# A change to a kernel

A Trainium2 kernel in raw Bass. Each change is traced through the code before it is run; then its result is given, and at the end why.

## The inputs

From the reference program:

~~~python
D_MODEL = 2048
BATCH = 1
SEQ = 256
DEPTH = 1
HEAD_DIM = 128
N_MIX_HEADS = D_MODEL // HEAD_DIM
A_HEADS = N_MIX_HEADS // 4
B_HEADS = (N_MIX_HEADS - A_HEADS) // 2
C_HEADS = N_MIX_HEADS - A_HEADS - B_HEADS
A_DK = HEAD_DIM
A_DV = HEAD_DIM
A_W = A_HEADS * A_DK
B_W = B_HEADS * HEAD_DIM
C_W = C_HEADS * HEAD_DIM
MIX_W = A_W + B_W + C_W
IN_SPLITS = [A_W, A_W, A_W, A_W, B_W, B_W, B_W, B_HEADS, C_W, C_W, C_W]
IN_COLS = sum(IN_SPLITS)
A_CHUNK = 64
B_Q_BLOCK = 128
C_BLOCK = 256
C_TOPK = 3
C_Q_BLOCK = 64
D_FF = 5632
CONV_W = 3
PLE_DIM = 256
EPS = 1e-6
TINY = 1e-30
NEG = -1e30
MIX_WIDTH = D_MODEL
BLOCK = 128
SWA_HEADS = 16
SWA_KV_HEADS = 2
SWA_HEAD_DIM = 64
SWA_GROUP = SWA_HEADS // SWA_KV_HEADS
WINDOW = 128
REL_BUCKETS = 32
REL_MAX_DIST = 128
MLA_HEADS = 8
MLA_Q_RANK = 384
MLA_KV_RANK = 128
MLA_NOPE_DIM = 128
MLA_ROPE_DIM = 64
MLA_V_DIM = 128
MLA_QK_DIM = MLA_NOPE_DIM + MLA_ROPE_DIM
ROPE_THETA = 10000.0
D_FF_2 = 4 * D_MODEL
OFF_SWA_Q = 0
def setup_inputs(seed=0):
    out = dict(first_inputs(seed))
    for name, value in second_inputs(seed + 1).items():
        if name != "x":
            out[name + "_2"] = value
    return out
def setup_inputs(seed=0):
    import zlib
    import numpy as np
    out = dict(_drawn_inputs(seed))
    spreads = {}
    factors = {'attn_norm': 3.946,
     'fox_bf': 4.395,
     'hgrn_onorm': 8.0,
     'fox_qnorm': 8.0,
     'fox_knorm': 8.0,
     'moba_qnorm': 8.0,
     'moba_knorm': 8.0,
     'ffn_norm': 4.233,
     'conv_b': 8.0,
     'ple_norm': 64.0,
     'b_mod_2': 5.096,
     'attn_norm_g_2': 8.0,
     'swa_sinks_2': 200.0,
     'rel_bias_2': 12.301,
     'mla_q_norm_g_2': 31.587,
     'mla_kv_norm_g_2': 38.469,
     'mlp_norm_g_2': 22.836,
     'final_norm_g_2': 21.845}
    for name, (base, spread) in spreads.items():
        noise = np.random.default_rng([zlib.crc32(name.encode()), seed]).standard_normal(out[name].shape)
        drawn = base * np.exp(spread * noise) if base else spread * noise
        out[name] = __import__('jax').numpy.asarray(drawn.astype(out[name].dtype))
    for name, factor in factors.items():
        out[name] = (out[name] * factor).astype(out[name].dtype)
    return out
~~~

## The kernel

This version passes the check below. Parts that the changes do not touch are left out, as marked.

~~~python
from contextlib import ExitStack
import numpy as np
import concourse.bass as bass
from concourse import mybir
F32 = mybir.dt.float32
F32R = mybir.dt.float32r
ACT = mybir.ActivationFunctionType
ALU = mybir.AluOpType
AX = mybir.AxisListType
P = 128
T = 256
DM = 2048
KB = DM // P
EPS = 1e-6
TINY = 1e-30
NEG = -1e30
HD = 128
A_H, B_H, C_H = 4, 6, 6
D_FF = 5632
D_FF2 = 8192
SWA_H, SWA_D, SWA_KV = 16, 64, 2
MLA_H, MLA_N, MLA_R = 8, 128, 64
MLA_QR, MLA_KVR = 384, 128
REL = 32
LVL = [1, 2, 4, 8, 16, 32, 64]
LN_SPLIT = 2.0 ** -40
SLOPES = [float(np.float32(2.0) ** np.float32(-8.0 * (i + 1) / C_H)) for i in range(C_H)]
CH = 8
NC1 = D_FF // (CH * P)
CH_LAST = D_FF // P - CH * NC1
NC2 = D_FF2 // (CH * P)
U_A, U_B, U_C = 16, 19, 18
U_OUT = 8
U_FFN1 = 3 * D_FF // P
# ... lines 35 to 40 stand in the diff
HS = 4
LOOK = 3
NMOD = 2 * 6 * KB
MOD_SLOTS = 2
COLS = {}
_n = 0
for _name, _k in (("attn", 16), ("ffn", 16), ("ple", 16), ("attn2", 16), ("mlp2", 16), ("final", 16),
                  ("fq", 1), ("fk", 1), ("mq", 1), ("mk", 1), ("onorm", 1), ("lb", 4),
                  ("qn", 3), ("kvn", 1), ("bf", 1), ("sink", 16), ("eps", 1), ("bmod", 96), ("conv", 4 * (D_FF // P))):
    COLS[_name] = (_n, _k)
    _n += _k
NPAR = _n
HROWS = 32 + 2 * B_H
def stages(*names):
    return {n: i + 1 for i, n in enumerate(names)}
class Counts:
    def __init__(self, eng, **start):
        self.eng, self.n, self.i, self.per = eng, dict(start), None, {}
    def val(self, name, value):
        step = self.per.get(name, 0)
        return value + self.i * step if step else value
    def loop(self, times, body, **per):
        before = dict(self.n)
        with self.eng.Fori(0, times) as i:
            self.i, self.per = i, per
            body()
        up = {k: self.n[k] - before[k] for k in self.n}
        assert all(up[k] == per.get(k, 0) for k in up), (up, per)
        self.i, self.per = None, {}
        for k in up:
            self.n[k] = before[k] + times * up[k]
H_EXP, H_REC, H_KEY, H_LNIN, H_LN, H_SCAN, H_SIGQ, H_SILUQ = 10, (12, 14), 16, 18, 19, 20, 22, 24
H_V, H_LV, H_STEP, H_GATE = 26, 26, 4, 36
H_END = H_LV + H_STEP * (len(LVL) + 1)
def timed(*events):
    return stages(*[n for _, n in sorted(events, key=lambda e: e[0])])
HA = timed((H_EXP, "exp_nf"), (H_EXP, "lb_exp"), (H_LN, "ln"), (H_SIGQ, "sig_q"), (H_V + 1, "vtok"),
           *[(H_LV + H_STEP * n + 1, f"exp{m}") for n, m in enumerate(LVL + [128])], (H_GATE, "sig_g"),
           (H_END, "at01"), (H_END + 1, "sq"), (H_END + 2, "rms"))
HV = timed((H_EXP, "lb_d"), (H_LNIN, "ln_in"), (H_SCAN, "w_free_q"), (H_SILUQ, "silu_q"),
           *[(H_LV + H_STEP * n + d, f"{w}{m}") for n, m in enumerate(LVL + [128]) for d, w in ((0, "dec"), (1, "kq"))],
           (H_GATE + 1, "silu_g"), (H_END + 2, "rstd"), (H_END + 3, "done"))
HP = timed((H_V, "vT"), *[(H_LV + H_STEP * n, f"lvl{m}") for n, m in enumerate([0] + LVL + [128])],
           (H_END + 1, "o"), (H_END + 2, "var"), (H_END + 3, "rstd"))
def build(nc, a):
    ctx = ExitStack()
    with ctx:
        base = [16512]
        def at(name, shape, off_kb, dt=F32):
            return nc.alloc_sbuf_tensor_at(name, shape, dt, offset=base[0] + int(off_kb * 1024))
        def sem(name):
            return ctx.enter_context(nc.semaphore(name))
        raw = at("raw", [P, RAW, 2048], 0)
        wh = at("wh", [P, HS, 1024], 32, F32R)
        wl = at("wl", [P, HS, 1024], 48, F32R)
        modraw = at("modraw", [P, MOD_SLOTS, 1024], 64)
        cb = at("cb", [P, 2048], 72)
        tbias = at("tbias", [P, SWA_H, T], 112)
# ... lines 99 to 110 left out
        lat = at("lat", [P, 28, T], 148)
# ... lines 112 to 173 left out
        rel_dram = nc.dram_tensor("rel_rows", [SWA_H, 384], F32, kind="Internal").ap()
        c_dram = nc.dram_tensor("c_silu", [KB, P], F32, kind="Internal").ap()
        s_raw = [sem(f"raw_loaded{i}") for i in range(RAW)]
        s_round, s_split, s_used, s_evac = map(sem, ("hi_rounded", "lo_ready", "half_used", "block_taken"))
# ... lines 178 to 216 left out
        for name, nu, nb in (("A", U_A, 16), ("B", U_B, 19), ("C", U_C, 18), ("out", U_OUT, 16), ("outb", U_OUT, 16),
                             ("ffn1", U_FFN1 - KB // 4, 2 * (D_FF // P) + KB * NC1), ("plep", U_PLEP, 8),
                             ("down1", KB // 4, KB), ("pleg", U_PLEG, 16),
                             ("in2", U_IN2, U_IN2), ("uq", U_UQ, 6), ("ukv", U_UKV, 8),
# ... lines 221 to 223 left out
            b0 += nb
# ... lines 225 to 239 left out
            if kind == "eight":
                return [(h, [(t, t) for t in range(8)], True, True)]
            if kind == "quad":
                return [(2 * h + b, [(4 * b + k, k) for k in range(4)], True, True) for b in range(2)]
            raise ValueError(kind)
        NBLK = {"full": 1, "eight": 2, "quad": 4}
        XPAIR = [xs[:, k, :, :] for k in range(KB)]
        XFFN = XPAIR[0:8] + [xc[:, k, :, :] for k in range(8)]
        XP = [px[:, k, :, :] for k in range(2)]
        XD = [xd[:, k, :, :] for k in range(KB)]
        XOF = {"attn": XPAIR, "ffn": XFFN, "ple": XPAIR, "attn2": XD, "mlp2": XD}
        XLAT = [xlat[:, k, :, :] for k in range(4)]
        XMIX = {"out": [xm[:, k, :, :] for k in range(KB // 2)] + XPAIR[8:16], "out2": XPAIR[8:16] + XPAIR[0:8]}
        SCALED = {"B": U_A, "C": U_A + U_B, "out": U_A + U_B + U_C,
                  "pleg": U_A + U_B + U_C + 2 * (D_FF // P)}
        SCALED["in2"] = SCALED["pleg"] + U_PLEG
        SCALED["ffn2"] = SCALED["in2"] + U_IN2
        hpairs = lambda buf, n=CH: [buf[:, j, :, :] for j in range(n)]
        FIRST_BLOCKS, ENTRY_SUMS = 4, (4, 6)
        MOD_UNIT = 5
        JOB_LAG = 3
        LEVELS = LVL + [128]
        FOX_V, FOX_J, MOBA_N = 8, 13, 2 * U_C - 8
        MOBA_V = {30: 0, 34: 1}
        MIX_AT = 29
        MOBA_J = 1
        REL_AT, VT_AT, LAT, SWA_EARLY, SWA_J = 24, 8, 19, 6, 8
        MLA_J = 2
        SQ_EIGHT, SQ_QUAD, SQ_PLE = 5, 3, 10
        SUM_EIGHT, SUM_QUAD, SUM_PLE = (9, 13), (7,), (14, 22, 30)
        def share(n, i, first, end):
            i, m = i - first, end - first
            return range(n * i // m, n * (i + 1) // m) if 0 <= i < m else ()
        normed_in = lambda u: share(KB, u, 3, 14)
        LATE_MODS = 18
        POOL_MODS = NMOD - LATE_MODS
        fox_steps = lambda i: share(B_H + JOB_LAG, i, FOX_J, MOBA_N)
        moba_steps = lambda i: share(C_H + JOB_LAG, i, MOBA_J, 2 * U_OUT - 1)
        SWA_STEP = [SWA_J + 2 * s if s < SWA_EARLY else LAT + 2 + s - SWA_EARLY for s in range(SWA_H + JOB_LAG)]
        swa_steps = lambda i: [s for s, at_half in enumerate(SWA_STEP) if at_half == i]
        mla_steps = lambda i: share(MLA_H + JOB_LAG, i, MLA_J, 2 * U_OUT - 1)
        out_taken = lambda steps, i: [j - JOB_LAG for j in steps(i) if j >= JOB_LAG]
        qt = lambda t: slice(t * P, (t + 1) * P)
        into = lambda j, n: strip[:, 2 * B_H - 1 - j:2 * B_H - 1 - j + n]
        into2 = lambda j: strip2[:, 2 * B_H - 1 - j:2 * B_H - 1 - j + HROWS]
        spread2 = lambda j: pick[:, j:j + 1].to_broadcast([HROWS, P])
        spread = lambda j, n: ident[0:n, j:j + 1].to_broadcast([n, P])
        part = lambda t: slice(P * t, P * (2 * t + 1))
        keys = lambda t: P * (t + 1)
        def fox_job(h):
            sel = ident[0:B_H, h:h + 1]
            return dict(scores=lambda t: [(sec[:, S0 + h, qt(t)], sec[:, S0 + B_H + h, 0:keys(t)]),
                                          (sel.to_broadcast([B_H, P]), fnp[:, 1, 0:keys(t)])],
                        bias=causal, scale=1.0, slope=None, sink=None, row=lambda t: fqt[:, B_H * t + h:B_H * t + h + 1],
                        v=[vt[:, q, h * P:(h + 1) * P] for q in range(2)], rows=slice(0, P), out=mix[:, A_H + h, :])
        def moba_job(h):
            return dict(scores=lambda t: [(sec[:, S1 + h, qt(t)], sec[:, S1 + C_H + h, 0:keys(t)])],
                        bias=dist, scale=None, slope=SLOPES[h], sink=None,
# ... lines 298 to 307 stand in the diff
            r = slice(SWA_D * (h % 2), SWA_D * (h % 2) + SWA_D)
            kv = h % SWA_KV
            return dict(scores=lambda t: [(sec2[r, SWA_Q[h // 2], qt(t)], sec2[r, SWA_K, 0:keys(t)])],
                        bias=tbias[:, h, ::-1], scale=SWA_D ** -0.5, slope=None, sink=col("sink", h),
                        v=[vt[:, 0, q * P + kv * SWA_D:q * P + (kv + 1) * SWA_D] for q in range(2)],
                        rows=r, out=mix[r, h // 2, :])
        def mla_job(h):
            r = slice(MLA_R * (h % 2), MLA_R * (h % 2) + MLA_R)
            return dict(scores=lambda t: [(lat[:, QN + h, qt(t)], lat[:, KN + h, 0:keys(t)]),
                                          (lat[r, QR + h // 2, qt(t)], sec2[r, KR, 0:keys(t)])],
                        bias=causal, scale=(MLA_N + MLA_R) ** -0.5, slope=None, sink=None,
                        v=[vt[:, q, h * P:(h + 1) * P] for q in range(2)], rows=slice(0, P), out=mix[:, 8 + h, :])
        @block.sync
        def _(sp):
            def load_x(g):
                sp.dma_start(x[:, 4 * g:4 * g + 4, :], a["x"][:, 4 * g:4 * g + 4, :]).then_inc(s_x[g], 16)
            sp.dma_start(par[:, :], a["par"]).then_inc(s_par, 16)
            load_x(0)
            sp.dma_start(raw[:, 0, 0:1024], a["w"][0, :, 0:1024]).then_inc(s_w0, 16)
            load_x(1)
            sp.dma_start(raw[:, 0, 1024:2048], a["w"][0, :, 1024:2048]).then_inc(s_raw[0], 16)
            sp.dma_start(raw[:, 1, 0:1024], a["w"][1, :, 0:1024]).then_inc(s_w2, 16)
            sp.dma_start(raw[:, 1, 1024:2048], a["w"][1, :, 1024:2048]).then_inc(s_raw[1], 16)
            load_x(2)
            load_x(3)
            for u in range(2, RAW):
                sp.dma_start(raw[:, u, :], a["w"][u, :, :]).then_inc(s_raw[u], 16)
            for dst, src in ((ident[:, :], a["ident"]), (dist[:, :], a["dist"]), (causal[:, :], a["causal"])):
                sp.dma_start(dst, src).then_inc(s_const, 16)
            sp.dma_start(hmask[:, :, :], a["hmask"]).then_inc(s_hm, 16)
            rounds, rest = divmod(UNITS - RAW, RAW)
            with sp.Fori(0, rounds) as i:
                for r in range(RAW):
                    sp.wait_ge(s_split, i * (2 * RAW) + 2 * r + 2)
                    sp.dma_start(raw[:, r:r + 1, :],
                                 a["w"][bass.ds(i * RAW + (RAW + r), 1), :, :].rearrange("a p n -> p a n")
                                 ).then_inc(s_raw[r], 16)
            for r in range(rest):
                u = RAW * (rounds + 1) + r
                sp.wait_ge(s_split, 2 * (u - RAW) + 2)
                sp.dma_start(raw[:, r, :], a["w"][u, :, :]).then_inc(s_raw[r], 16)
            for q in range(4):
                sp.wait_ge(s_fin, q + 1)
                sp.dma_start(a["out"][:, 4 * q:4 * q + 4, :], y[:, 4 * q:4 * q + 4, :]).then_inc(s_out, 16)
            sp.wait_ge(s_out, 64)
        @block.gpsimd
        def _(pool):
            pool.dma_start(crow[:, :], a["c"]).then_inc(s_c, 16)
            pool.wait_ge(s_raw[1], 16)
            for n in range(MOD_SLOTS):
                pool.dma_start(modraw[:, n, :], a["wmod"][n, :, :]).then_inc(s_modl[n], 16)
            pool.wait_ge(s_crow, 1)
            pool.dma_start(c_dram, crow[:, :]).then_inc(s_cw, 16)
            pool.wait_ge(s_cw, 16)
            pool.dma_start(cb[:, :], bass.AP(tensor=c_dram.tensor, offset=0, ap=[[0, P], [1, KB * P]])).then_inc(s_cb, 16)
            with pool.Fori(0, POOL_MODS // MOD_SLOTS - 1) as i:
                for n in range(MOD_SLOTS):
                    pool.wait_ge(s_modu, i * MOD_SLOTS + n + 1)
# ... lines 366 to 380 left out
            for g in range(4):
                src = bass.AP(tensor=rel_dram.tensor, offset=g * 4 * 384, ap=[[1, P], [384, 4], [1, T]])
                pool.dma_start(tbias[:, 4 * g:4 * g + 4, :], src).then_inc(s_rb, 16)
# ... lines 384 to 389 left out
        def _(pe):
            c = Counts(pe, h=0, b=0, hp=0)
            def unit(kind, src, xwait=None, between=None, joined=False):
                for half in range(2):
# ... lines 394 to 398 left out
                    for bi, tiles, first, last in gemm_blocks(kind, half):
                        if first and b + bi >= 4:
                            pe.wait_ge(s_evac, c.val("b", b + bi - 3))
                        out = PS[(b + bi) % 4]
                        for n, (t, k) in enumerate(tiles):
# ... lines 404 to 407 left out
                            xh, xl, pair = src[k][:, 0, :], src[k][:, 1, :], src[k].rearrange("p a t -> p (a t)")
# ... lines 409 to 426 left out
            def early_sums(n, i, at):
                if i in at:
                    square_sums(n, at.index(i))
# ... lines 430 to 523 left out
            def first_blocks():
                for h in range(2 * FIRST_BLOCKS):
                    q, t = divmod(h, FIRST_BLOCKS)
                    if h in ENTRY_SUMS:
                        g = 2 * ENTRY_SUMS.index(h)
# ... lines 529 to 605 left out
            def eights(name, src, between, n):
                for u in range(U_OUT):
                    unit("eight", src[0:8], XS[name] if u == 0 else None, lambda q: between(2 * u + q))
                for u in range(U_OUT):
                    unit("eight", src[8:16], XS[name] + 8 if u == 0 else None,
                         lambda q: early_sums(n, 2 * u + q, SUM_EIGHT))
            eights("mix", XMIX["out"], moba, N_FFN)
            def down(buf):
                c.n["hp"] += CH
                pe.wait_ge(s_h, c.val("hp", c.n["hp"]))
                for _ in range(KB // 2):
                    unit("eight", hpairs(buf))
            def ups(src, n=CH, name=None, late_sums=None, joined=False):
                for j in range(n):
                    unit("full", src, XS[name] if name and j == 0 else None, joined=joined)
# ... lines 621 to 625 left out
            for _ in range(NC1 - 1):
# ... lines 627 to 633 left out
            for _ in range(2 * U_PLEP):
                hh, b = c.n["h"], c.n["b"]
                pe.wait_ge(s_split, hh + 1)
                for q in range(2):
                    pe.wait_ge(s_evac, b + q - 3)
# ... lines 639 to 641 left out
                            w = slice((4 * q + 2 * r + k) * P, (4 * q + 2 * r + k + 1) * P)
                            hi, lo = wh[:, hh % HS, w], wl[:, hh % HS, w]
                            nc.tensor.matmul(out, hi, XP[k][:, 0, :], start=k == 0, stop=False)
                            nc.tensor.matmul(out, hi, XP[k][:, 1, :], start=False, stop=False)
                            m = nc.tensor.matmul(out, lo, XP[k][:, 0, :], start=False, stop=k == 1)
                m.then_inc(s_used, 1)
                c.n["h"] += 1
                c.n["b"] += 2
            pe.wait_ge(s_h, CH * NC1 + CH_LAST)
            c.n["hp"] += CH_LAST
            for u in range(KB // 4):
                unit("quad", hpairs(hs, CH_LAST), between=lambda q: early_sums(N_PLE, 2 * u + q, SUM_QUAD), joined=True)
            def pleg(i):
                early_sums(N_ATTN2, i, SUM_PLE)
                if i == REL_AT:
                    pe.wait_ge(s_rl, 32)
                    nc.tensor.matmul(PS[5][0:SWA_H, 0:384], relb[:, :], oneh[:, :], start=True, stop=True).then_inc(s_rp, 1)
            for u in range(U_PLEG):
                unit("full", XPAIR, XS["ple"] if u == 0 else None, lambda q: pleg(2 * u + q))
                for g in ((1, 2), (3,))[u] if u < 2 else ():
                    square_sums(N_PLE, g)
            def swa(i):
                if i == 4:
                    square_sums(N_ATTN2, 3)
                if i == VT_AT:
                    pe.wait_ge(s_rr, 1)
                    pe.wait_ge(s_evac, FIRST["in2"][1] + SWA_V + 1)
                    for t in range(2):
                        m = nc.tensor.transpose(PS[7][:, qt(t)], sec2[:, SWA_V, qt(t)], ident[:, :])
                    m.then_inc(s_vT, 1)
                if i == LAT + 1:
                    pe.wait_ge(s_hsq, 13)
                    pe.wait_ge(s_oe, J_SWA + SWA_EARLY - JOB_LAG)
                    for k in range(3):
                        m = nc.tensor.matmul(PS[7][:, 0:T], ones[:, :], hsq4[:, k, :], start=k == 0, stop=k == 2)
                    m.then_inc(s_hss, 1)
                    nc.tensor.matmul(PS[7][:, T:2 * T], ones[:, :], hsq4[:, 3, :], start=True, stop=True).then_inc(s_hss, 1)
                for j in swa_steps(i):
                    if j == JOB_LAG:
                        pe.wait_ge(s_vt, 7)
                    if j == SWA_EARLY:
                        pe.wait_ge(s_hrms, 4)
                    if j % 2 == 0 and j < SWA_H:
                        pe.wait_ge(s_evac, FIRST["in2"][1] + SWA_Q[j // 2] + 1)
                    job_step(J_SWA, swa_job, SWA_H, j)
            pe.wait_ge(s_sh, 2)
            for u in range(U_IN2):
                unit("full", XD, XS["attn2"] if u == 0 else None, lambda q: swa(2 * u + q), True)
            pe.wait_ge(s_cl, 3)
            for n in range(2 * (U_UQ + U_UKV)):
                swa(2 * U_IN2 + n)
                r = n - ROPE_AT
                if 0 <= r < len(ROPE):
                    if r == 0:
                        pe.wait_ge(s_cs, 32)
                        pe.wait_ge(s_lg, J_MLA)
                    if r >= 2:
# ... lines 699 to 711 stand in the diff
                            t = (2 * q + r) * len(src) + k
                            hi, lo = wh[:, hh % HS, t * P:(t + 1) * P], wl[:, hh % HS, t * P:(t + 1) * P]
                            nc.tensor.matmul(out, hi, pair[:, 0, :], start=k == 0, stop=False)
                            nc.tensor.matmul(out, hi, pair[:, 1, :], start=False, stop=False)
                            m = nc.tensor.matmul(out, lo, pair[:, 0, :], start=False, stop=k == len(src) - 1)
                m.then_inc(s_used, 1)
                c.n["h"] += 1
                c.n["b"] += nb
            def mla(i):
                if i == 0:
                    pe.wait_ge(s_evac, FIRST["out2"][1])
                    pe.wait_ge(s_oe, J_MLA)
                if i < MLA_H // 2:
                    v_transposes(7, lat[:, VN:VN + MLA_H, :], i)
                for j in mla_steps(i):
                    if j == 0:
                        pe.wait_ge(s_kvr, len(ROPE))
                    job_step(J_MLA, mla_job, MLA_H, j)
            eights("mix2", XMIX["out2"], mla, N_MLP2)
            pe.wait_ge(s_sh, 4)
            ups(XD, name="mlp2", late_sums=N_MLP2, joined=True)
            ups(XD, joined=True)
            pe.wait_ge(s_xs, XS["mlp2n"] + KB)
            for _ in range(NC2 // 2 - 1):
                for q in range(2):
                    down(hs2[q])
                    ups(XPAIR)
            down(hs2[0])
            c.n["hp"] += CH
            pe.wait_ge(s_h, c.n["hp"])
            def token_sums(src, first, last):
                for t in range(2):
                    m = nc.tensor.matmul(PS[4 + t][:, 0:1], src[:, qt(t)], ones[:, 0:1], start=first, stop=last)
                m.then_inc(s_ssq, 1)
            def final_sums(i):
                if i in SUM_EIGHT:
                    g = SUM_EIGHT.index(i)
                    pe.wait_ge(s_sqs, 4 * N_FINAL + g + 1)
                    token_sums(sqs[:, g, :], g == 0, False)
            for u in range(KB // 2):
                unit("eight", hpairs(hs2[1]), between=lambda q: final_sums(2 * u + q))
            assert c.n["h"] == 2 * UNITS and c.n["b"] == FIRST["end"][1]
            pe.wait_ge(s_sqs, 4 * N_FINAL + 3)
            token_sums(sqs[:, 2, :], False, False)
            for k in range(4):
                pe.wait_ge(s_lsq, k + 1)
                token_sums(sq[:, 1, k, :], False, k == 3)
            pe.wait_ge(s_rcol, 1)
            for t in range(2):
                m = nc.tensor.matmul(PS[6][:, qt(t)], rcol[:, t:t + 1].to_broadcast([P, P]), ident[:, :], start=True, stop=True)
            m.then_inc(s_rrow, 1)
        @block.scalar
        def _(act):
            c = Counts(act, h=0, b=0, t=0, g=0, y=0, k=0)
            def rnd(h):
                if h < 2 * UNITS:
                    u = h // 2
                    if h == 0:
                        act.wait_ge(s_w0, 16)
                    elif h == 2:
                        act.wait_ge(s_w2, 16)
                    elif h in (1, 3):
                        act.wait_ge(s_raw[u], 16)
                    elif h % 2 == 0:
                        v = 16 * (u // RAW + 1)
                        act.wait_ge(s_raw[u % RAW], v + c.i * (c.per["h"] * 16 // (2 * RAW)) if c.per else v)
                    if h >= HS:
                        act.wait_ge(s_used, c.val("h", h - HS + 1))
                    nc.scalar.activation(wh[:, h % HS, :], raw[:, u % RAW, (h % 2) * 1024:(h % 2 + 1) * 1024],
                                         ACT.Copy).then_inc(s_round, 1)
            def step(after=None, between=None, first=None, late=None):
                for q in range(2):
                    if first and q == 0:
                        first()
                    rnd(c.n["h"] + LOOK)
                    c.n["h"] += 1
                    if after and q == 0:
                        after()
                    if late and q == 1:
                        late()
                    if between:
                        between(q)
            def half_copy(tmps):
                n = c.n["t"]
                act.wait_ge(s_used, c.val("h", c.n["h"]))
                slots = tmps.shape[1]
                if n >= slots:
                    act.wait_ge(s_scl, c.val("t", n - slots + 1))
                nc.scalar.activation(tmps[:, n % slots, :], PS[c.n["b"] % 4][:, T:2 * T], ACT.Copy).then_inc(s_hc, 1)
                c.n["t"] += 1
                c.n["b"] += 1
            low_half = lambda: half_copy(tk)
            low_half_a = lambda: half_copy(tk_a)
            def steps(n):
                for _ in range(n):
                    step()
# ... lines 808 to 814 stand in the diff
                    act.wait_ge(s_sqs, 4 * n + g - 1)
                nc.scalar.activation(sq[:, g % 2, :, :], x[:, 4 * g:4 * g + 4, :], ACT.Square).then_inc(s_sq, 1)
            def early_squares(n, i, first, every, ready):
                g, r = divmod(i - first, every)
                if r == 0 and 0 <= g < 3:
                    ready(g)
                    squares(n, g)
            def root_table():
                nc.scalar.activation(small[:, 36:37], col("eps"), ACT.Sqrt)
            def root(n):
                act.wait_ge(s_ssq, 4 * n + 4)
                nc.scalar.activation(RSTD[n][:, 0:T], PS[4][:, 0:T], ACT.Sqrt, scale=1.0 / DM, bias=col("eps")).then_inc(s_rms, 1)
            def hi_x(name, ks):
                for k in ks:
                    nc.scalar.activation(XOF[name][k][:, 0, 0:T], x[:, k, :], ACT.Copy, scale=GAIN[name][:, k:k + 1]
                                         ).then_inc(s_yh, 1)
            def shift_hi(n, shift):
                act.wait_ge(s_mod, n + 1)
                nc.scalar.activation(xd[:, :, 0, T:T + 2], shift.unsqueeze(2).to_broadcast([P, KB, 2]), ACT.Copy
                                     ).then_inc(s_sh, 1)
            def hi_normed(ks):
                for k in ks:
                    act.wait_ge(s_yn, k + 1)
                    nc.scalar.activation(xs[:, k, 0, :], yn[:, k % 4, :], ACT.Identity, bias=SH2[:, k:k + 1]
                                         ).then_inc(s_yh, 1)
            def his(phase, dsts, srcs):
                act.wait_ge(s_used, 2 * FIRST[phase][0])
                for d, s in zip(dsts, srcs):
                    nc.scalar.activation(d[:, 0, :], s, ACT.Copy).then_inc(s_yh, 1)
            def add_bias(phase, j, dst, fn=ACT.Identity):
                act.wait_ge(s_scl, SCALED[phase] + j + 1)
                nc.scalar.activation(dst, tb[:, j % 2, 0:T], fn, bias=tb[:, j % 2, T:T + 1]).then_inc(s_evac, 1)
            def head_norm(m, s0, i):
                if 0 <= i < 3:
                    for j in (2 * i, 2 * i + 1):
                        if j >= 2:
                            act.wait_ge(s_hss, 6 * m + j - 1)
                        nc.scalar.activation(hsq[:, j % 2, :], sec[:, s0 + 2 * j:s0 + 2 * j + 2, :]
                                             .rearrange("p a t -> p (a t)"), ACT.Square).then_inc(s_hsq, 1)
                if i == 3:
                    act.wait_ge(s_hss, 6 * m + 6)
                    nc.scalar.activation(hrs[:, :], PS[6][0:HROWS, 0:T], ACT.Sqrt, scale=1.0 / HD,
                                         bias=col("eps")[0:HROWS, :]).then_inc(s_hrms, 1)
            def v_copy(n, g, bank=None):
                act.wait_ge(s_vT, n + g + 1)
                nc.scalar.activation(vt[:, :, 2 * g * P:(2 * g + 2) * P],
                                     PS[6 + g % 2 if bank is None else bank][:, :].rearrange("p (t c) -> p t c", t=2), ACT.Copy).then_inc(s_vt, 1)
            def job_step(j0, make, n, j):
                if 0 <= j - 3 < n:
                    d, J = make(j - 3), j0 + j - 3
                    act.wait_ge(s_pv, J + 1)
                    nc.scalar.activation(d["out"], PS[7][d["rows"], 0:T], ACT.Copy).then_inc(s_oe, 1)
                if 0 <= j - 2 < n:
                    J = j0 + j - 2
                    act.wait_ge(s_tr, J + 1)
                    if J >= 2:
                        act.wait_ge(s_pv, J - 1)
                    nc.scalar.activation(probT[:, J % 2, :], PS[6][:, 0:3 * P], ACT.Copy).then_inc(s_pt, 1)
# ... lines 873 to 995 left out
            def eights(phase, jobs_done, between, n, into_next, mixed, begin=None):
# ... lines 997 to 1000 left out
                def second(i):
                    if i:
                        act.wait_ge(s_evac, b + i)
                        hi_x(into_next, [i - 1])
                    early_squares(n, i, SQ_EIGHT, 4, lambda g: act.wait_ge(s_evac, b + 4 * g + 4))
# ... lines 1006 to 1010 left out
                act.wait_ge(s_evac, b + KB)
# ... lines 1012 to 1057 left out
            for _ in range(NC1 - 1):
# ... lines 1059 to 1066 left out
            def proj_take(n):
                act.wait_ge(s_used, c.n["h"])
                act.wait_ge(s_evac, FIRST["plep"][1] + 2 * n)
                for q in range(2):
                    nc.scalar.activation(mix[:, 4 * n + 2 * q:4 * n + 2 * q + 2, :].rearrange("p a t -> p (a t)"),
                                         PS[(FIRST["plep"][1] + 2 * n + q) % 4][:, :], ACT.Copy).then_inc(s_evac, 1)
# ... lines 1073 to 1082 left out
            def last_down(i):
                if i:
                    act.wait_ge(s_evac, b + 2 * i)
                    hi_x("ple", (2 * i - 2, 2 * i - 1))
                early_squares(N_PLE, i, SQ_QUAD, 2, lambda g: act.wait_ge(s_evac, b + 4 * g + 4))
            for u in range(KB // 4):
                step(between=lambda q: last_down(2 * u + q))
            act.wait_ge(s_evac, b + KB)
# ... lines 1091 to 1118 left out
            def swa(i):
# ... lines 1120 to 1122 left out
                if i == LAT - 1:
                    act.wait_ge(s_evac, FIRST["in2"][1] + CKV + 1)
# ... lines 1125 to 1130 left out
                for k in (0, 1, 2) if i == LAT + 5 else (3,) if i == LAT + 6 else ():
                    act.wait_ge(s_qk, 2 + k // 3)
                    nc.scalar.activation(XLAT[k][:, 0, :], sec2[:, CQ + k, :], ACT.Copy).then_inc(s_ch, 1)
# ... lines 1134 to 1142 left out
            for n in range(len(LATENT_BANKS)):
# ... lines 1144 to 1150 left out
            latent_take(len(LATENT_BANKS) - 1)
# ... lines 1152 to 1166 left out
            def relu2(n):
# ... lines 1168 to 1171 left out
                act.wait_ge(s_evac, FIRST["ffn2"][1] + n + 1)
# ... lines 1173 to 1184 left out
            for _ in range(NC2 // 2 - 2):
                ffn2_body(lambda: h_hi(hs2[1], CH - 1))
            downs2(lambda: h_hi(hs2[1], CH - 1))
            def weighted(k):
                act.wait_ge(s_evac, FIRST["end"][1] - KB + k + 1)
# ... lines 1190 to 1194 left out
            def final(i):
                if i:
                    weighted(i - 1)
                early_squares(N_FINAL, i, SQ_EIGHT, 4, lambda g: act.wait_ge(s_evac, FIRST["end"][1] - KB + 4 * g + 4))
# ... lines 1199 to 1208 left out
        def _(dve):
# ... lines 1210 to 1236 left out
            def take(dst):
                nc.vector.tensor_reduce(dst, bank()[:, :].rearrange("p (a t) -> p t a", a=2), AX.X, ALU.add
                                        ).then_inc(s_evac, 1)
            def take_scaled(dst, tmps, by):
# ... lines 1241 to 1243 left out
                nc.vector.tensor_tensor(tmp, bank()[:, 0:T], tmp, ALU.add).then_inc(s_evac, 1)
                dve.wait_ge(s_evac, c.val("b", c.n["b"]))
# ... lines 1246 to 1250 left out
            def add_joined(ks):
                for k in ks:
                    nc.vector.tensor_tensor(x[:, k, :], bank()[:, 0:T], x[:, k, :], ALU.add).then_inc(s_evac, 1)
                dve.wait_ge(s_evac, c.n["b"])
            def add_blocks(ks, gate=None):
                bs = [bank() for _ in ks]
                for q in range(2):
# ... lines 1258 to 1266 left out
                    else:
                        for i in ins:
                            i.then_inc(s_evac, 1)
# ... lines 1270 to 1310 left out
            def take_rstd(phase, j, by):
                if j >= 2:
                    dve.wait_ge(s_evac, FIRST[phase][1] + j - 1)
                nc.vector.tensor_tensor(tb[:, j % 2, :], bank()[:, 0:T + 2], by[:, :], ALU.mult).then_inc(s_scl, 1)
            def lo(ready, pair, src, shift=None):
                dve.wait_ge(s_yh, ready + 1)
                hi = pair[:, 0, :].bitcast(F32)
                if shift is None:
                    m = nc.vector.tensor_tensor(pair[:, 1, :], src, hi, ALU.subtract)
                else:
                    m = nc.vector.scalar_tensor_tensor(pair[:, 1, :], src, shift, hi, ALU.add, ALU.subtract)
# ... lines 1322 to 1420 left out
            def decays(k):
# ... lines 1422 to 1431 left out
                mask = hmask[:, 0 if prev == 0 else 1 + LVL.index(prev), :].unsqueeze(1).to_broadcast([P, A_H, P])
# ... lines 1433 to 1445 left out
            def hgrn(i):
# ... lines 1447 to 1456 left out
                if i in H_REC:
                    n = 2 * H_REC.index(i)
# ... lines 1459 to 1633 left out
            for _ in range(NC1 - 1):
# ... lines 1635 to 1644 left out
            dve.wait_ge(s_evac, FIRST["down1"][1])
# ... lines 1646 to 1699 left out
            def swa(i):
# ... lines 1701 to 1706 left out
                for k in range(2):
# ... lines 1708 to 1717 left out
                    if i == LAT + 6 + k:
                        for j in (3,) if k else range(3):
                            dve.wait_ge(s_ch, j + 1)
                            nc.vector.tensor_tensor(XLAT[j][:, 1, :], sec2[:, CQ + j, :], XLAT[j][:, 0, :].bitcast(F32),
# ... lines 1722 to 1734 left out
            def latent_take(n):
                if LATENT_BANKS[n] == 2:
                    b = FIRST["uq"][1] + sum(LATENT_BANKS[:n])
                    dve.wait_ge(s_evac, b)
                    nc.vector.tensor_copy(LATENT_DST[n][0], PS[b % 4][:, :]).then_inc(s_evac, 1)
# ... lines 1740 to 1750 left out
            for n in range(len(LATENT_BANKS)):
                half((lambda: latent_take(n - 1)) if n else None, after=lambda: (swa(2 * U_IN2 + n), rope(n - ROPE_AT)),
                     pre=lambda: swa_jobs(2 * U_IN2 + n))
                c.n["b"] += LATENT_BANKS[n]
            tail(lambda: latent_take(len(LATENT_BANKS) - 1))
# ... lines 1756 to 1764 left out
            dve.wait_ge(s_evac, FIRST["out2"][1])
            eights("out2", J_END, mla, mla_jobs, N_MLP2, "mlp2", G1, lambda: shift_lo(1, SH2))
            def relu2(j):
# ... lines 1768 to 1770 left out
                dve.wait_ge(s_evac, c.val("b", c.n["b"]))
# ... lines 1772 to 1804 left out
            for _ in range(NC2 // 2 - 2):
# ... lines 1806 to 1816 left out
_OUT = "out_0_dram"
def kernel(**inputs):
    import concourse.bacc as bacc
    from concourse.bass_utils import run_bass_kernel_spmd as run
    i = {k: np.asarray(v) for k, v in inputs.items()}
    f32 = np.float32
    def feature_major(m):
        return np.ascontiguousarray(m.T.reshape(-1, P, m.shape[0]).transpose(1, 0, 2))
    def tiles(m):
        k, n = m.shape
        return m.reshape(k // P, P, n // P, P).transpose(2, 1, 0, 3)
    w = np.zeros((UNITS, P, 2, 8, P), f32)
    at = [0]
    def put(t, per_half):
        b, _, k, _ = t.shape
        if per_half == 0:
            w[at[0]:at[0] + b] = t.reshape(b, P, 2, 8, P)
            at[0] += b
        else:
            t = t.reshape(b // (2 * per_half), 2, per_half, P, k, P).transpose(0, 3, 1, 2, 4, 5)
            n = t.shape[0]
            w[at[0]:at[0] + n, :, :, 0:per_half * k] = t.reshape(n, P, 2, per_half * k, P)
            at[0] += n
    def row_halves_apart(n):
        t = w[0:n].transpose(2, 0, 1, 3, 4).copy()
        w[0:n] = t.reshape(n, 2, P, 8, P).transpose(0, 2, 1, 3, 4)
    w_in = i["w_in"][0]
    a_w, b_w, c_w = A_H * HD, B_H * HD, C_H * HD
    o = 4 * a_w + 3 * b_w
    put(tiles(w_in[:, a_w:2 * a_w]), 0)
    row_halves_apart(A_H)
    put(tiles(w_in[:, 0:a_w]), 0)
    put(tiles(w_in[:, 2 * a_w:o]), 0)
    put(tiles(w_in[:, o:o + P]), 0)
    put(tiles(w_in[:, o + B_H:o + B_H + 3 * c_w]), 0)
    for k in (0, KB // 2):
        put(tiles(i["w_out"][0])[:, :, k:k + KB // 2, :], 1)
    gate, up, down = (i[k][0] for k in ("w_gate", "w_up", "w_down"))
    n = CH * P
    for c in range(NC1 + 1):
        put(tiles(gate[:, c * n:(c + 1) * n]), 0)
        if c:
            put(tiles(down[(c - 1) * n:c * n, :]), 1)
        put(tiles(up[:, c * n:(c + 1) * n]), 0)
    put(tiles(i["w_ple_proj"][0]), 4)
    put(tiles(down[NC1 * n:, :]), 2)
    put(tiles(i["w_ple_gate"][0]), 0)
    w2 = i["w_in_2"][0]
    q, kv = SWA_H * SWA_D, SWA_D
    kr = q + 2 * SWA_KV * kv + MLA_QR + MLA_KVR
    lat = q + 2 * SWA_KV * kv
    order = [g * (SWA_H // SWA_KV) + j for j in range(SWA_H // SWA_KV) for g in range(SWA_KV)]
    swa_cols = np.concatenate([np.arange(h * SWA_D, (h + 1) * SWA_D) for h in order])
    w2q = w2[:, swa_cols]
    put(tiles(np.concatenate([w2[:, q + SWA_KV * kv:lat], w2[:, q:q + SWA_KV * kv], w2q[:, 0:3 * P], w2[:, lat:kr],
                              w2q[:, 3 * P:q], w2[:, kr:], w2[:, kr:]], axis=1)), 0)
    uq = i["w_uq_2"][0].reshape(MLA_QR, MLA_H, MLA_N + MLA_R)
# ... lines 1874 to 1879 stand in the diff
    ff1, ff2 = i["w_ff1_2"][0], i["w_ff2_2"][0]
    for c in range(NC2 + 2):
        if c >= 2:
            put(tiles(ff2[(c - 2) * n:(c - 1) * n, :]), 1)
        if c < NC2:
            put(tiles(ff1[:, c * n:(c + 1) * n]), 0)
    assert at[0] == UNITS
    par = np.zeros((P, NPAR), f32)
    def param(name, v):
        o, k = COLS[name]
        par[:, o:o + k] = v.reshape(k, P).T
    for name, key in (("attn", "attn_norm"), ("ffn", "ffn_norm"), ("ple", "ple_norm"), ("attn2", "attn_norm_g_2"),
                      ("mlp2", "mlp_norm_g_2"), ("final", "final_norm_g_2"), ("fq", "fox_qnorm"), ("fk", "fox_knorm"),
                      ("mq", "moba_qnorm"), ("mk", "moba_knorm"), ("onorm", "hgrn_onorm"), ("lb", "lb_logits"),
                      ("qn", "mla_q_norm_g_2"), ("kvn", "mla_kv_norm_g_2"), ("bmod", "b_mod_2")):
        param(name, i[key])
    par[0:B_H, COLS["bf"][0]] = i["fox_bf"][0]
    par[:, COLS["eps"][0]] = EPS
    par[:, COLS["sink"][0]:COLS["sink"][0] + SWA_H] = i["swa_sinks_2"].reshape(-1)[order]
    taps = np.concatenate([i["conv_w"][0], i["conv_b"]], axis=0).reshape(4, -1, P)
    par[:, COLS["conv"][0]:] = taps.transpose(2, 1, 0).reshape(P, -1)
    p_, j_ = np.arange(P)[:, None], np.arange(T)[None, :]
    seen = j_ <= P + p_
    dist = np.where(seen, -(P + p_ - j_), -1e33).astype(f32)
    causal = np.where(seen, 0.0, NEG).astype(f32)
    s_, t_ = np.arange(P)[:, None], np.arange(P)[None, :]
    hmask = np.stack([s_ == t_] + [(s_ // (2 * m) == t_ // (2 * m)) & (s_ // m % 2 == 0) & (t_ // m % 2 == 1)
                                   for m in LVL], axis=1).astype(f32)
    d = 2 * P - 1 - np.arange(3 * P)
    ok = (d >= 0) & (d < P)
    nf = np.maximum(d, 1).astype(f32)
    far = REL // 2 + (np.log(nf / f32(REL // 2)) / f32(np.log(P / (REL // 2))) * f32(REL // 2)).astype(np.int32)
    bucket = np.where(ok, np.where(d < REL // 2, d, np.minimum(far, REL - 1)), REL)
    oneh = (np.arange(REL + 1)[:, None] == bucket[None, :]).astype(f32)
    rel = np.concatenate([i["rel_bias_2"][:, order], np.full((1, SWA_H), NEG, f32)], axis=0)
    half = MLA_R // 2
    freq = f32(10000.0) ** (-np.arange(half, dtype=f32) / f32(half))
    ang = (np.arange(T, dtype=f32)[None, :] * freq[:, None])[np.arange(P) % half]
    sign = np.where(np.arange(P) % MLA_R < half, -1.0, 1.0).astype(f32)[:, None]
    cossin = np.stack([np.cos(ang), sign * np.sin(ang)], axis=1).astype(f32)
    swap = np.where(np.arange(P) % MLA_R < half, np.arange(P) + half, np.arange(P) - half)
    perm = (np.arange(P)[:, None] == swap[None, :]).astype(f32)
    arrays = {
        "w": w.reshape(UNITS, P, 2048),
        "wmod": np.ascontiguousarray(i["w_mod_2"][0].T).reshape(6 * KB, P, 2, 1024).transpose(0, 2, 1, 3).reshape(NMOD, P, 1024),
        "x": feature_major(i["x"][0]), "p": feature_major(i["p"][0, 0]),
        "c": i["c_2"].reshape(KB, P),
        "par": par, "ident": np.eye(P, dtype=f32), "dist": dist, "causal": causal, "hmask": hmask,
        "rel": rel, "oneh": np.concatenate([oneh[:, 382::-1], oneh[:, 383:]], axis=1), "cossin": cossin, "perm": perm,
    }
    nc = bacc.Bacc("TRN2", target_bir_lowering=False, num_devices=1)
    aps = {}
    for name, v in arrays.items():
        arrays[name] = v = np.ascontiguousarray(v)
        aps[name] = nc.dram_tensor(f"in_{name}", v.shape, mybir.dt.from_np(v.dtype), kind="ExternalInput").ap()
    aps["out"] = nc.dram_tensor(_OUT, (P, KB, T), F32, kind="ExternalOutput").ap()
    build(nc, aps)
    r = run(nc, [{f"in_{k}": v for k, v in arrays.items()}], core_ids=[0])
    got = r.results[0][_OUT]
    return got.transpose(2, 1, 0).reshape(1, T, DM)
~~~

## The check

Each version is built for the chip and then run in the instruction-level simulator with its race detector on. The run must end, and the outputs must be finite and agree with the reference within bounds. A version can fail by a data race, a semaphore race, a deadlock, NaN or inf, wrong values, a read of memory that it has not written, or a refusal by the build. The simulator fills memory that was never written with NaN and refuses most reads of bytes that still belong to an earlier tile.

## Change 1, to the kernel above

~~~diff
--- before.py
+++ after.py
@@ -35,6 +35,7 @@
 U_PLEP, U_PLEG = 2, 16
 U_IN2 = 15
 U_UQ, U_UKV = 3, 2
+KEY_HALVES = (0, 0, 1, 0, 1, 0, 1, 0, 1, 0)
 U_FFN2 = 2 * D_FF2 // P
 UNITS = U_A + U_B + U_C + 2 * U_OUT + U_FFN1 + U_PLEP + U_PLEG + U_IN2 + U_UQ + U_UKV + 2 * U_OUT + U_FFN2
 RAW = 4
@@ -298,10 +299,11 @@
                         v=[vt[:, q, h * P:(h + 1) * P] for q in range(2)], rows=slice(0, P), out=mix[:, A_H + B_H + h, :])
         SWA_V, SWA_K, SWA_Q, CQ, CKV, KR = 0, 1, (2, 3, 4, 9, 10, 11, 12, 13), 5, 8, 14
         QN, QR, KN, VN = 0, 8, 12, 20
-        LATENT_BANKS = [1] * (2 * U_UQ) + [2] * (2 * U_UKV)
-        _dst = [lat[:, o + q:o + q + 2, :].rearrange("p a t -> p (a t)")
-                for o, n in ((QR, 4), (QN, 8), (VN, 8), (KN, 8)) for q in range(0, n, 2)]
-        LATENT_DST = [_dst[sum(LATENT_BANKS[:n]):sum(LATENT_BANKS[:n + 1])] for n in range(len(LATENT_BANKS))]
+        LATENT_BANKS = [2 if key else 1 for key in KEY_HALVES]
+        FIRST_KEY = KEY_HALVES.index(1)
+        _dst = [iter([lat[:, o + q:o + q + 2, :].rearrange("p a t -> p (a t)") for o, n in parts for q in range(0, n, 2)])
+                for parts in (((QR, 4), (QN, 8)), ((VN, 8), (KN, 8)))]
+        LATENT_DST = [[next(_dst[key]) for _ in range(1 + key)] for key in KEY_HALVES]
         ROPE = [sec2[:, KR, :]] + [lat[:, QR + q, :] for q in range(4)]
         ROPE_AT = 2
         def swa_job(h):
@@ -699,13 +701,13 @@
                         pe.wait_ge(s_kvr, r - 1)
                     pe.wait_ge(s_evac, FIRST["uq"][1] + (r + 1) // 2)
                     nc.tensor.matmul(PS[4 + r % 2][:, 0:T], perm[:, :], ROPE[r], start=True, stop=True).then_inc(s_pm, 1)
-                if n == 2 * U_UQ:
+                if n == FIRST_KEY:
                     pe.wait_ge(s_cl, 4)
                 hh, b, nb = c.n["h"], c.n["b"], LATENT_BANKS[n]
                 pe.wait_ge(s_split, hh + 1)
-                src = XLAT[0:3] if n < 2 * U_UQ else XLAT[3:4]
+                src = XLAT[3:4] if KEY_HALVES[n] else XLAT[0:3]
                 for q in range(nb):
-                    pe.wait_ge(s_evac, b - 3 if nb == 1 else b - 2)
+                    pe.wait_ge(s_evac, b + q - 3)
                     for r in range(2):
                         out = PS[(b + q) % 4][:, r * T:(r + 1) * T]
                         for k, pair in enumerate(src):
@@ -808,7 +810,7 @@
             def latent_take(n):
                 b, q = FIRST["uq"][1] + sum(LATENT_BANKS[:n]), LATENT_BANKS[n] - 1
                 act.wait_ge(s_used, c.n["h"])
-                act.wait_ge(s_evac, b)
+                act.wait_ge(s_evac, b + q)
                 nc.scalar.activation(LATENT_DST[n][q], PS[(b + q) % 4][:, :], ACT.Copy).then_inc(s_evac, 1)
             def squares(n, g):
                 if 4 * n + g >= 2:
@@ -1874,6 +1876,11 @@
     put(tiles(np.concatenate([uq[:, :, MLA_N:].reshape(MLA_QR, -1), uq[:, :, :MLA_N].reshape(MLA_QR, -1)], axis=1)), 2)
     ukv = i["w_ukv_2"][0].reshape(MLA_KVR, MLA_H, MLA_N + HD)
     put(tiles(np.concatenate([ukv[:, :, MLA_N:].reshape(MLA_KVR, -1), ukv[:, :, :MLA_N].reshape(MLA_KVR, -1)], axis=1)), 4)
+    first = at[0] - U_UQ - U_UKV
+    halves = w[first:at[0]].transpose(0, 2, 1, 3, 4).reshape(-1, P, 8, P).copy()
+    turn = [iter(range(0, 2 * U_UQ)), iter(range(2 * U_UQ, 2 * (U_UQ + U_UKV)))]
+    for h, key in enumerate(KEY_HALVES):
+        w[first + h // 2, :, h % 2] = halves[next(turn[key])]
     w_out2 = np.concatenate([i["w_out_2"][0][swa_cols], i["w_out_2"][0][q:]], axis=0)
     for k in (0, KB // 2):
         put(tiles(w_out2)[:, :, k:k + KB // 2, :], 1)
~~~

### Trace

1. Hunks in order.
 - Constants: new `KEY_HALVES`, ten entries.
 - Block setup: `LATENT_BANKS`, `FIRST_KEY` and `LATENT_DST` reorder the writes to `lat` slots QN 0-7, QR 8-11, KN 12-19 and VN 20-27.
 - PE: the `s_cl` wait for 4 moves to `n == FIRST_KEY`; `src` is chosen by key; the `s_evac` wait becomes `b + q - 3` on PS[0..3].
 - ACT `latent_take`: the `s_evac` wait becomes `b + q`.
 - Host: the ten halves of the last five units of `w` are permuted.

2. Counts. Zeros stand at 0, 1, 3, 5, 7, 9 (six, equal to 2*U_UQ). Ones stand at 2, 4, 6, 8 (four, equal to 2*U_UKV). Banks are 1,1,2,1,2,1,2,1,2,1, with first blocks at F+0,1,2,4,5,7,8,10,11,13 and the end at F+14, where F is `FIRST["uq"][1]`. The old total was 6 + 8 = 14, so the phase table's 6 and 8 still lead to `FIRST["out2"]`.

3. Destinations. The query iterator holds QR 2 + QN 4 = 6 pairs, one per query half. The key iterator holds VN 4 + KN 4 = 8 pairs, two per key half. Half 0 gets QR 8-9, half 1 QR 10-11, half 2 VN 20-23, half 3 QN 0-1, half 6 KN 12-15, half 8 KN 16-19, half 9 QN 6-7. Neither iterator is overdrawn.

4. Does the host order match? `put` with per_half 2 and k = 3 makes six halves of six tiles, rope columns first. With per_half 4 and k = 1 it makes four halves of four tiles, V first. `w[first:at[0]]` is (5,P,2,8,P); transposed and reshaped it is (10,P,8,P), and `.copy()` guards the overwrite. The target `w[first + h // 2, :, h % 2]` is (P,8,P). Half 2 takes source 6 (V heads 0-3), half 9 takes source 5 (last QN), and half 8 takes source 9 (last KN). PE indexes `t = (2*q + r)*len(src) + k`: 0..3 for keys, 0..5 for queries. Layout and consumer agree.

5. Is XLAT[3] ready at n = 2? PE has `pe.wait_ge(s_cl, 4)` there, and halves 4, 6 and 8 follow on the same engine. ACT makes its high part at i = LAT+6 = 25, DVE its low part at i = 26, both inside in2 (i = 0..29). The wait asks nothing of a later PE step, so it neither reads early nor closes a cycle.

6. Is the weaker PE wait enough? Formerly ACT and DVE both waited `b` and could increment in either order, so `b - 2` was needed. Now DVE has `dve.wait_ge(s_evac, b)` for q = 0 and ACT has `act.wait_ge(s_evac, b + q)` for q = 1. Half 2: DVE needs F+2 and raises it to F+3, then ACT raises it to F+4. Single halves have q = 0 and wait b. Count k+1 therefore means that blocks 0..k are all taken, since each increment sits on the copying instruction and fires at its completion.

7. Bank reuse. Block F+j reuses the bank of F+j-4, free at count F+j-3.
 - n = 0 waits F-3.
 - n = 2 waits F-1, then F.
 - n = 3 (block F+4) waits F+1, half 0's take.
 - n = 4 (blocks F+5, F+6) waits F+2, then F+3, the latter being DVE's copy of F+2, the same bank as F+6.
 - n = 8 (F+11, F+12) waits F+8, then F+9.
 - n = 9 (F+13) waits F+10.
 While PE writes F+6, ACT may still read F+3 in another bank, so no PSUM conflict arises. Out2's first blocks wait `b+bi-3` under the same strict numbering.

8. Can takes read before matmuls finish? ACT waits `s_used` at `c.n["h"]`. DVE's used wait belongs to `half`, whose body is left out and unchanged; the same call wraps the take as before.

9. Does ACT's new dependence on DVE deadlock? Pair takes now fall in DVE iterations 3, 5, 7 and 9. DVE's take of half 2 needs half 2 on PE and count F+2, which ACT supplies with takes 0 and 1, before its own take of half 2. Half 2 on PE needs F, `s_cl` 4 and its split. PE reaches half 4's second bank with F+3, given by DVE after half 2 alone. Half 5 (F+7) needs F+4, ACT's take of half 2. No edge points forward.

10. Do SWA steps close a loop? `SWA_STEP` for late s is 15+s, so the last, s = 18, falls at i = 33, n = 3, beside the first pair take. `pre=swa_jobs(33)` precedes DVE's take. In the printed ACT code step 18 only copies job 15's output, and its `s_pv` comes from PE ahead of half 3. DVE's job body is not printed, but all job 15 stages up to probT belong to steps 15-17. No cycle shows.

11. Rope runs at n = 2..6. PE waits F+(r+1)//2: F+1 for QR 8-9 and F+2 for QR 10-11, still blocks 0 and 1. DVE's rope comes after its take in each iteration; the take does not wait on that rope. PE reads banks 4 and 5 for rope only, apart from the latent four.

12. Are VN and KN written too early over something live? VN is now written from n = 2 instead of n = 6. `lat` covers 148-176 KB; the other allocations are left out, so an alias cannot be excluded or shown. XD, if it lay there, is finished once `s_used` passes in2. `vt`, which SWA reads until n = 3, is a separate name.

13. Who reads last? `mla` begins with `pe.wait_ge(s_evac, FIRST["out2"][1])` = F+14, covering half 9's QN and every pair. DVE waits the same value. `tail` with n = 9 finds one bank and copies nothing on DVE; ACT's last take waits F+13 and completes the count.

14. Weighing: no fault is found in the printed lines. The riskiest access is PE writing block F+6 over bank content F+2; it closes by `b + q - 3` together with ACT's `b + q`, which fixes the increment order. What remains open is an unseen alias of VN/KN and the unseen DVE ordering. The forecast is a pass.

Verdict before the run: it passes the check (chance of passing: 83 in 100).

### Result

The version passed the check.

## Why change 1 passed

A near version failed with a semaphore race:

~~~text
SemaphoreRace: PE (I-9733) waits for semaphore $107 block_taken >= 311, which can be met by Activation (I-18062) (incremented it to 311) and also by DVE (I-23429) (incremented it to 312): on hardware the wait may pass after either.
~~~

From that version to this one:

~~~diff
--- before.py
+++ after.py
@@ -708,5 +708,5 @@
                 src = XLAT[3:4] if KEY_HALVES[n] else XLAT[0:3]
                 for q in range(nb):
-                    pe.wait_ge(s_evac, b - 3 if nb == 1 else b - 2)
+                    pe.wait_ge(s_evac, b + q - 3)
                     for r in range(2):
                         out = PS[(b + q) % 4][:, r * T:(r + 1) * T]
@@ -811,5 +811,5 @@
                 b, q = FIRST["uq"][1] + sum(LATENT_BANKS[:n]), LATENT_BANKS[n] - 1
                 act.wait_ge(s_used, c.n["h"])
-                act.wait_ge(s_evac, b)
+                act.wait_ge(s_evac, b + q)
                 nc.scalar.activation(LATENT_DST[n][q], PS[(b + q) % 4][:, :], ACT.Copy).then_inc(s_evac, 1)
             def squares(n, g):
~~~

The likeliest break is a count inside a pair. `KEY_HALVES` sets single banks between pairs, so a pair's second block reuses the bank of the preceding pair's first block, which DVE empties. Half 4 starts at F+5, with F = 308 from the phase table. Its second block, F+6, needs F+2 taken, which is count F+3 = 311.

The near version waits `b - 2` = 311 there. Its ACT take waits only `b`, as DVE's does, so ACT can raise the count to 311 and DVE to 312. The message names exactly those increments; the PE instruction is therefore likely half 4's wait. If ACT comes first, PE may write F+6 into the bank DVE still reads.

This version's `act.wait_ge(s_evac, b + q)` holds ACT until DVE's increment. 311 then has one source, DVE's copy of F+2, and `pe.wait_ge(s_evac, b + q - 3)` asks for F+2 before block F+5 and F+3 before F+6.

In the kernel before the change, pairs followed pairs, and `b - 2` fell on a completed pair or on single blocks, which protected the same lines. The deciding rule, that an increment which a wait does not count must be ordered after the wait or after the increments that it counts, agrees with the message.

The trace in hindsight. The forecast was right. Steps 6 and 7 decided it: ACT's `b + q` puts DVE first, and half 4 waits F+2, then F+3. False words: step 11, "PE reads banks 4 and 5": PE writes them, `PS[4 + r % 2]`, and has no PSUM read port. Step 1, "the last five units of `w`": they are the last five put so far, `w[first:at[0]]`; the units of the second output projection and of the second feed-forward follow them in `w`. Steps 8, 10, 11 and 12 rested partly on left-out lines: the body of `half`, DVE's jobs and the other allocations. The pass settles, for the simulator's run, the doubts over an alias of VN or KN and over DVE ordering; on a chip they are not run.

To carry over. When single-bank and two-bank blocks are interleaved on one counter that two engines increment, recompute whether each wait falls inside a pair, and check that the increment that such a wait does not count is ordered after the wait or after the increments that it counts.
